# A change to a kernel

A Trainium2 kernel in Tile for eight cores. Each change is traced through the code before it is run; then its result is given, and at the end why.

## The reference

~~~python
import jax, jax.numpy as jnp
from jax import lax
import numpy as np
D_MODEL = 1024
BATCH = 1
SEQ = 256
DEPTH = 2
HGRN_HEADS = 8
HGRN_EXPAND = 128
HGRN_VDIM = 128
HGRN_KEY_WIDTH = HGRN_HEADS * HGRN_EXPAND
HGRN_VAL_WIDTH = HGRN_HEADS * HGRN_VDIM
HGRN_SCALE = HGRN_EXPAND ** -0.5
CHUNK = 64
F_MIN = 1e-6
CONV_CH = D_MODEL
CONV_K = 3
D_FF = 2816
N_EXPERTS = 8
TOP_K = 2
EPS = 1e-6
N_DENSE = (DEPTH + 1) // 2
N_MOE = DEPTH // 2
IN_SPLITS = (HGRN_KEY_WIDTH, HGRN_KEY_WIDTH, HGRN_VAL_WIDTH, HGRN_VAL_WIDTH,
             CONV_CH, CONV_CH, CONV_CH, D_MODEL, D_MODEL)
IN_WIDTH = sum(IN_SPLITS)
kernel_name = "hgrn2_shortconv_gated_merge_moe"
def rms_norm(x, w):
    xf = x.astype(jnp.float32)
    y = xf * lax.rsqrt(jnp.mean(xf * xf, axis=-1, keepdims=True) + EPS)
    return (y * w.astype(jnp.float32)).astype(x.dtype)
def split_projection(h, w):
    outs = []
    start = 0
    for width in IN_SPLITS:
        outs.append(jnp.einsum('bsd,de->bse', h, w[:, start:start + width]))
        start += width
    return outs
def hgrn2_chunk_recurrence(q, k, v, log_f):
    bsz, seq, nh, kd = q.shape
    vd = v.shape[-1]
    n_chunks = seq // CHUNK
    def to_chunks(t):
        return t.reshape(bsz, n_chunks, CHUNK, nh, t.shape[-1]).transpose(1, 0, 3, 2, 4)
    causal = jnp.tril(jnp.ones((CHUNK, CHUNK), dtype=bool))[:, :, None]
    def step(state, inp):
        qc, kc, vc, gc = inp
        cum = jnp.cumsum(gc, axis=2)
        diff = cum[:, :, :, None, :] - cum[:, :, None, :, :]
        decay = jnp.where(causal, jnp.exp(jnp.where(causal, diff, 0.0)), 0.0)
        scores = jnp.einsum('bhtk,bhtsk,bhsk->bhts', qc, decay, kc)
        o = (jnp.einsum('bhts,bhsv->bhtv', scores, vc)
             + jnp.einsum('bhtk,bhkv->bhtv', qc * jnp.exp(cum), state))
        last = cum[:, :, -1:, :]
        state = (jnp.exp(last[:, :, 0, :])[..., None] * state
                 + jnp.einsum('bhsk,bhsv->bhkv', kc * jnp.exp(last - cum), vc))
        return state, o
    s0 = jnp.zeros((bsz, nh, kd, vd), jnp.float32)
    _, o = lax.scan(step, s0, (to_chunks(q), to_chunks(k), to_chunks(v), to_chunks(log_f)))
    return o.transpose(1, 0, 3, 2, 4).reshape(bsz, seq, nh, vd)
def hybrid_mixer(h, w_in, lb, g_norm_w, conv_w, w_proj_hgrn, w_proj_conv, w_out):
    bsz, seq, _ = h.shape
    q, f_logit, i_in, g_out, b_gate, c_gate, u, gate_a, gate_b = split_projection(h, w_in)
    def heads(t):
        return t.reshape(bsz, seq, HGRN_HEADS, -1).astype(jnp.float32)
    z = heads(f_logit)
    lbh = lb.astype(jnp.float32).reshape(HGRN_HEADS, HGRN_EXPAND)
    f = lbh + (1.0 - lbh) * jax.nn.sigmoid(z)
    log_f = jnp.log(jnp.maximum(f, F_MIN))
    k = (1.0 - lbh) * jax.nn.sigmoid(-z)
    qh = jax.nn.silu(heads(q)) * HGRN_SCALE
    o = hgrn2_chunk_recurrence(qh, k, heads(i_in), log_f)
    o = rms_norm(o, g_norm_w) * jax.nn.silu(heads(g_out))
    y_a = jnp.einsum('bse,ed->bsd', o.reshape(bsz, seq, HGRN_VAL_WIDTH).astype(h.dtype), w_proj_hgrn)
    v = b_gate * u
    vp = jnp.pad(v, ((0, 0), (CONV_K - 1, 0), (0, 0)))
    conv = conv_w[0] * vp[:, 0:seq, :]
    for j in range(1, CONV_K):
        conv = conv + conv_w[j] * vp[:, j:j + seq, :]
    y_b = jnp.einsum('bse,ed->bsd', c_gate * conv, w_proj_conv)
    merged = jax.nn.sigmoid(gate_a) * y_a + jax.nn.sigmoid(gate_b) * y_b
    return jnp.einsum('bsd,de->bse', merged, w_out)
def swiglu(h, w1, w3, w2):
    a = jnp.einsum('bsd,df->bsf', h, w1)
    b = jnp.einsum('bsd,df->bsf', h, w3)
    return jnp.einsum('bsf,fd->bsd', jax.nn.silu(a) * b, w2)
def moe_swiglu(h, router_w, w1, w3, w2):
    bsz, seq, d = h.shape
    t = h.reshape(bsz * seq, d)
    logits = jnp.einsum('td,de->te', t, router_w).astype(jnp.float32)
    top_vals, top_idx = lax.top_k(logits, TOP_K)
    top_w = jax.nn.softmax(top_vals, axis=-1)
    gates = jnp.sum(jax.nn.one_hot(top_idx, N_EXPERTS, dtype=jnp.float32) * top_w[..., None], axis=1)
    gates = gates.astype(h.dtype)
    out = jnp.zeros_like(t)
    for e in range(N_EXPERTS):
        a = t @ w1[e]
        b = t @ w3[e]
        out = out + gates[:, e:e + 1] * ((jax.nn.silu(a) * b) @ w2[e])
    return out.reshape(bsz, seq, d)
def setup_float32(seed: int = 0) -> dict:
    key = jax.random.key(0)
    ks = jax.random.split(key, 20)
    nrm = lambda k, shape, fan_in: jax.random.normal(k, shape, jnp.float32) * (fan_in ** -0.5)
    gain = lambda k, shape: 1.0 + 0.05 * jax.random.normal(k, shape, jnp.float32)
    return {
        "x": jax.random.normal(ks[0], (BATCH, SEQ, D_MODEL), jnp.float32),
        "w_in": nrm(ks[1], (DEPTH, D_MODEL, IN_WIDTH), D_MODEL),
        "lower_bounds": 0.1 * jax.random.normal(ks[2], (DEPTH, HGRN_KEY_WIDTH), jnp.float32),
        "hgrn_norm_w": gain(ks[3], (DEPTH, HGRN_VDIM)),
        "conv_w": nrm(ks[4], (DEPTH, CONV_K, CONV_CH), CONV_K),
        "w_proj_hgrn": nrm(ks[5], (DEPTH, HGRN_VAL_WIDTH, D_MODEL), HGRN_VAL_WIDTH),
        "w_proj_conv": nrm(ks[6], (DEPTH, CONV_CH, D_MODEL), CONV_CH),
        "w_out": nrm(ks[7], (DEPTH, D_MODEL, D_MODEL), D_MODEL),
        "norm_mix": gain(ks[8], (DEPTH, D_MODEL)),
        "norm_ffn": gain(ks[9], (DEPTH, D_MODEL)),
        "dense_w1": nrm(ks[10], (N_DENSE, D_MODEL, D_FF), D_MODEL),
        "dense_w3": nrm(ks[11], (N_DENSE, D_MODEL, D_FF), D_MODEL),
        "dense_w2": nrm(ks[12], (N_DENSE, D_FF, D_MODEL), D_FF),
        "router_w": nrm(ks[13], (N_MOE, D_MODEL, N_EXPERTS), D_MODEL),
        "expert_w1": nrm(ks[14], (N_MOE, N_EXPERTS, D_MODEL, D_FF), D_MODEL),
        "expert_w3": nrm(ks[15], (N_MOE, N_EXPERTS, D_MODEL, D_FF), D_MODEL),
        "expert_w2": nrm(ks[16], (N_MOE, N_EXPERTS, D_FF, D_MODEL), D_FF),
        "final_norm": gain(ks[17], (D_MODEL,)),
    }
def reference_float32(x, w_in, lower_bounds, hgrn_norm_w, conv_w, w_proj_hgrn, w_proj_conv, w_out,
              norm_mix, norm_ffn, dense_w1, dense_w3, dense_w2, router_w,
              expert_w1, expert_w3, expert_w2, final_norm):
    lb_soft = jax.nn.softmax(lower_bounds.astype(jnp.float32), axis=0)
    lb_all = jnp.cumsum(lb_soft, axis=0) - lb_soft[0]
    for layer in range(DEPTH):
        h = rms_norm(x, norm_mix[layer])
        x = x + hybrid_mixer(h, w_in[layer], lb_all[layer], hgrn_norm_w[layer], conv_w[layer],
                             w_proj_hgrn[layer], w_proj_conv[layer], w_out[layer])
        h = rms_norm(x, norm_ffn[layer])
        if layer % 2 == 0:
            j = layer // 2
            x = x + swiglu(h, dense_w1[j], dense_w3[j], dense_w2[j])
        else:
            j = layer // 2
            x = x + moe_swiglu(h, router_w[j], expert_w1[j], expert_w3[j], expert_w2[j])
    return rms_norm(x, final_norm)
_drawn_inputs = setup_float32
def setup_float32(seed=0):
    import zlib
    import numpy as np
    out = dict(_drawn_inputs(seed))
    spreads = {}
    factors = {'lower_bounds': 4.987}
    for name, (base, spread) in spreads.items():
        noise = np.random.default_rng([zlib.crc32(name.encode()), seed]).standard_normal(out[name].shape)
        drawn = base * np.exp(spread * noise) if base else spread * noise
        out[name] = __import__('jax').numpy.asarray(drawn.astype(out[name].dtype))
    for name, factor in factors.items():
        out[name] = (out[name] * factor).astype(out[name].dtype)
    return out
def setup_inputs():
    return {k: jnp.asarray(v).astype(jnp.bfloat16) for k, v in setup_float32(0).items()}
def reference(**inputs):
    out = reference_float32(**{k: v.astype(jnp.float32) for k, v in inputs.items()})
    return jax.tree.map(lambda v: v.astype(jnp.bfloat16), out)
~~~

## The kernel

This version passes the check below. Parts that the changes do not touch are left out, as marked.

~~~python
import math
import numpy as np
import concourse.bass as bass
from concourse import mybir
BF = mybir.dt.bfloat16
F32 = mybir.dt.float32
H = mybir.dt.float16
AF = mybir.ActivationFunctionType
ALU = mybir.AluOpType
GROUPS = [list(range(8))]
T = 256
EPS = 1e-6
SCALE = 128 ** -0.5
ZMIN = -40.0
def input_shard_spec():
    c = ("core_a", "core_b", "hbm")
    return {
        "lower_bounds": (None, c),
        "conv_w": (None, None, c),
# ... lines 20 to 25 stand in the diff
        "expert_w1": (None, c, None, None),
        "expert_w3": (None, c, None, None),
        "expert_w2": (None, c, None, None),
    }
def kernel(tc, ins, outs):
    nc = tc.nc
    out = outs[0][0]
    pid = nc.sync.partition_id()
    pid_s = nc.scalar.partition_id()
    nc.scalar.preload_act_table_set("natural_log_exp_and_others")
    ij = np.arange(8)
    neg = np.where(ij[None, :] < ij[:, None], 0.0, -1e4).astype(np.float32)
    neg = np.broadcast_to(neg.reshape(1, 1, 64), (128, 4, 64)).reshape(128, 256)
    s_ = np.arange(64)
# ... lines 40 to 46 stand in the diff
        tc.sbuf_pool(name="wts", bufs=1),
        tc.sbuf_pool(name="act", bufs=1),
        tc.psum_pool(name="psum", bufs=8),
    ]
    cp, wp, ap, pp = [c.__enter__() for c in ctx]
    def ps(shape, dtype=F32):
        return pp.tile(shape, dtype, name="ps", tag="ps")
    wq = []
    def wload(dst, src, eng=None):
        i = (eng or nc.sync).dma_start(out=dst, in_=src)
        if len(wq) >= 3:
            tc.add_manual_dep(i.ins, wq[-3].ins.name,
                              mybir.DependencyInfo(mybir.DependencyClass.Sync, mybir.DependencyReason.DATA),
                              reason="pace")
        wq.append(i)
    xt = ap.tile([128, 2, 1024], BF, name="xt", tag="b4", bufs=6)
    nc.sync.dma_start(out=xt[:], in_=ins["x"][0].rearrange("(k p) c -> p k c", p=128))
# ... lines 64 to 70 stand in the diff
    nc.scalar.dma_start(out=cst[16:32, :], in_=ins["norm_ffn"].rearrange("l (k p) -> (l k) p", p=128))
    nc.scalar.dma_start(out=cst[32:40, :], in_=ins["final_norm"].rearrange("(k p) -> k p", p=128))
# ... lines 73 to 82 stand in the diff
        wv = ins["w_in"][l].rearrange("(k p) (g c) -> p k g c", p=128, g=9)
        for g in G_ORDER:
            t = wp.tile([128, 8, 128], BF, name="w2k", tag="w2k", bufs=14)
            wload(t[:], wv[:, :, g, bass.ds(pid * 128, 128)])
            w_in[l, g] = t
        for n in ("w_proj_conv", "w_proj_hgrn", "w_out"):
            t = wp.tile([128, 8, 128], BF, name="w2k", tag="w2k", bufs=14)
            wload(t[:], ins[n][l].rearrange("(k p) c -> p k c", p=128))
            w_pr[l, n] = t
    load_mixer(0)
    for n in ("dense_w1", "dense_w3"):
        dn[n] = wp.tile([128, 8, 352], BF, name=n)
        wload(dn[n][:], ins[n][0].rearrange("(k p) c -> p k c", p=128))
    dn["dense_w2"] = wp.tile([128, 3, 1024], BF, name="dense_w2")
    wload(dn["dense_w2"][:, 0:2], ins["dense_w2"][0, 0:256].rearrange("(k p) c -> p k c", p=128))
    wload(dn["dense_w2"][0:96, 2], ins["dense_w2"][0, 256:352])
    load_mixer(1)
# ... lines 100 to 109 stand in the diff
    dmask = cp.tile([64, 256], mybir.dt.uint16, name="dmask")
    nc.vector.tensor_copy(dmask[:], cc_[0:64, 256:512])
    idb = cp.tile([128, 128], BF, name="idb")
# ... lines 113 to 118 stand in the diff
    nc.vector.memset(rst[:], 1.0)
    nc.vector.memset(rst[:].rearrange("p (c s) -> p c s", c=4)[:, :, 0:1], 0.0)
    epsb = cp.tile([128, 1], F32, name="epsb")
    nc.vector.memset(epsb[:], EPS)
    pc = ps([128, 64], BF)
# ... lines 124 to 129 stand in the diff
    nc.scalar.activation(lbd[:, 1:2], lbd[:, 0:1], AF.Exp)
    nc.vector.tensor_scalar_add(lbd[:, 1:2], lbd[:, 1:2], 1.0)
    nc.vector.reciprocal(lbd[:, 2:3], lbd[:, 1:2])
    nc.vector.tensor_scalar(lbd[:, 3:4], lbd[:, 2:3], -1.0, 1.0, ALU.mult, ALU.add)
    lb_ap, omlb_ap = lbd[:, 2:3], lbd[:, 3:4]
    xg = ap.tile([128, 8, 256], H, name="xg", tag="xg", bufs=2)
    for h in range(2):
        pt = ps([128, 4, 256], BF)
        for k in range(4):
            for tb in range(2):
                nc.tensor.transpose(pt[:, k, tb * 128:(tb + 1) * 128],
                                    xt[:, tb, (h * 4 + k) * 128:(h * 4 + k + 1) * 128], idb[:])
        if h == 0:
            nc.vector.tensor_copy(xg[:, 0:4], pt[:])
        else:
            nc.scalar.copy(xg[:, 4:8], pt[:])
    po = ps([128, 256], BF)
    for tb in range(2):
        nc.tensor.transpose(po[:, tb * 128:(tb + 1) * 128], xo_t[:, tb, :], idb[:])
    x_own = ap.tile([128, 256], F32, name="x_own")
    nc.vector.tensor_copy(x_own[:], po[:])
    def allgather(src, tag):
        g = ap.tile([128, 8, 256], H, name=tag, tag="xg" if tag == "xg" else "b4", bufs=2 if tag == "xg" else 6)
        with tc.collective(replica_groups=GROUPS, shared_outs=[g[:]], sems=1) as c:
            (r,) = c.sems
            n = c.remote_dma_broadcast_einops(g[:], src[:], remote_sem=r, repeat="R p f -> S p R f")
            c.wait_inc(r, n, acquire=[g[:]])
        return g
    def alltoall(src, tag):
        g = ap.tile([128, 8, 256], H, name=tag, tag="b4", bufs=6)
        with tc.collective(replica_groups=GROUPS, shared_outs=[g[:]], sems=1) as c:
            (r,) = c.sems
            n = c.remote_dma_broadcast_einops(g[:], src[:], remote_sem=r, rearrange="R p S f -> S p R f")
            c.wait_inc(r, n, acquire=[g[:]])
        return g
    def bcast(t, n):
        return t.unsqueeze(1).to_broadcast([128, n, 256])
    def act_rstd(dst, src, n):
        lnt = ap.tile(list(dst.shape), F32, name="lnt", tag="lnt", bufs=2)
        nc.scalar.activation(lnt[:], src, AF.Ln, bias=epsb[:], scale=1.0 / n)
        nc.scalar.activation(dst, lnt[:], AF.Exp, scale=-0.5)
    def norm(xg, col):
        hT = ap.tile([128, 8, 256], H, name="hT")
        sq = ap.tile([128, 8, 256], BF, name="sq")
        for k in range(8):
            nc.vector.tensor_scalar_mul(hT[:, k], xg[:, k], cw[:, col + k:col + k + 1])
        for k in range(0, 8, 2):
            nc.scalar.activation(sq[:, k:k + 2], xg[:, k:k + 2], AF.Square)
        pS = ps([128, 256])
        for k in range(8):
            nc.tensor.matmul(pS[:], lhsT=ones[:], rhs=sq[:, k], start=(k == 0), stop=(k == 7))
        rstd = ap.tile([128, 256], F32, name="rstd")
        act_rstd(rstd[:], pS[:], 1024)
        return hT, sq, rstd
    def sigmoid_chain(z, sg, n):
        nc.vector.tensor_scalar_max(z, z, ZMIN)
        e = ap.tile([128, 768], F32, name="sig_e", tag="sig_e", bufs=2)
        L = e
        nc.scalar.activation(e[:, :n], z, AF.Exp, scale=-1.0)
        nc.scalar.activation(L[:, :n], e[:, :n], AF.Ln, bias=1.0)
        nc.scalar.activation(sg, L[:, :n], AF.Exp, scale=-1.0)
        return L
    def mixer(l, xg):
        hT, sq, rstd = norm(xg, 8 * l)
        def proj(g):
            p = ps([128, 256])
            for k in range(8):
                nc.tensor.matmul(p[:], lhsT=w_in[l, g][:, k, :], rhs=hT[:, k], start=(k == 0), stop=(k == 7))
            return p
        pf, pq = proj(1), proj(0)
        z = ap.tile([128, 512], F32, name="zfq")
        nc.vector.tensor_mul(z[:, 0:256], pf[:], rstd[:])
        nc.vector.tensor_mul(z[:, 256:512], pq[:], rstd[:])
        sg = ap.tile([128, 512], F32, name="sfq")
        L = sigmoid_chain(z[:], sg[:], 512)
        logf = ap.tile([128, 256], F32, name="logf", tag="t1", bufs=8)
        kt = ap.tile([128, 256], H, name="kt")
        if l == 0:
            nc.vector.tensor_scalar(logf[:], L[:, 0:256], -1.0, math.log(1e-6), ALU.mult, ALU.max)
            nc.vector.tensor_scalar(kt[:], sg[:, 0:256], -1.0, 1.0, ALU.mult, ALU.add)
        else:
            f = ap.tile([128, 256], F32, name="f", tag="t1", bufs=8)
            nc.vector.tensor_scalar(f[:], sg[:, 0:256], omlb_ap, lb_ap, ALU.mult, ALU.add)
            nc.vector.tensor_scalar(kt[:], f[:], -1.0, 1.0, ALU.mult, ALU.add)
            nc.vector.tensor_scalar_max(f[:], f[:], 1e-6)
            nc.scalar.activation(logf[:], f[:], AF.Ln)
        qh = ap.tile([128, 256], H, name="qh")
        nc.vector.scalar_tensor_tensor(qh[:], z[:, 256:512], SCALE, sg[:, 256:512], ALU.mult, ALU.mult)
        cum = ap.tile([128, 256], F32, name="cum")
        nc.vector.tensor_tensor_scan(cum[:], rst[:], logf[:], 0.0, ALU.mult, ALU.add)
        cum8 = cum[:].rearrange("p (b s) -> p b s", s=8)
        cum48 = cum[:].rearrange("p (c b s) -> p c b s", c=4, s=8)
        dM = ap.tile([128, 256], F32, name="dM", tag="t1", bufs=8)
        M = cum8[:, :, 3:4]
        nc.vector.tensor_sub(dM[:].rearrange("p (b s) -> p b s", s=8), cum8, M.to_broadcast([128, 32, 8]))
        eP = ap.tile([128, 256], BF, name="eP")
        eN = ap.tile([128, 256], BF, name="eN")
        nc.scalar.activation(eN[:], dM[:], AF.Exp, scale=-1.0)
        nc.scalar.activation(eP[:], dM[:], AF.Exp)
# ... lines 229 to 234 left out
        nc.vector.tensor_sub(ga4, Bt[:].unsqueeze(3).to_broadcast([128, 4, 8, 8]),
                             M4.unsqueeze(2).to_broadcast([128, 4, 8, 8]))
        nc.vector.tensor_add(ga[:, 0:256], ga[:, 0:256], cc_[:, 0:256])
# ... lines 238 to 241 left out
        nc.vector.tensor_sub(gb48(320), last.to_broadcast([128, 4, 8]), M4)
        nc.vector.tensor_copy(ga[:, 352:356].unsqueeze(2), last)
        ge = ap.tile([128, 360], BF, name="ge")
        nc.scalar.activation(ge[:, 0:352], ga[:, 0:352], AF.Exp)
        el = ap.tile([128, 4], F32, name="el")
        nc.scalar.activation(el[:], ga[:, 352:356], AF.Exp)
        qd = ap.tile([128, 256], BF, name="qd")
        kd = ap.tile([128, 256], BF, name="kd")
# ... lines 250 to 252 left out
        kS = ap.tile([128, 256], BF, name="kS")
        q1 = ap.tile([128, 256], BF, name="q1")
        qs = ap.tile([128, 256], BF, name="qs")
        gbc = lambda a: ge[:, a:a + 32].unsqueeze(2).to_broadcast([128, 32, 8])
# ... lines 257 to 259 left out
        kk = ap.tile([128, 4, 8, 64], BF, name="kk", tag="b4", bufs=6)
        ge4 = ge[:, 0:256].rearrange("p (c i j) -> p c i j", c=4, i=8)
        kd4 = kd[:].rearrange("p (c j s) -> p c j s", c=4, s=8)
        for c in range(4):
            nc.vector.tensor_mul(kk[:, c].rearrange("p i (j s) -> p i j s", s=8),
                                 kd4[:, c].unsqueeze(1).to_broadcast([128, 8, 8, 8]),
                                 ge4[:, c].unsqueeze(3).to_broadcast([128, 8, 8, 8]))
        pv = proj(2)
        vT = ap.tile([128, 256], H, name="vT")
        nc.vector.tensor_mul(vT[:], pv[:], rstd[:])
        pvt = ps([64, 4, 128], H)
        for c in range(4):
            nc.tensor.transpose(pvt[:, c, :], vT[:, c * 64:(c + 1) * 64], idh[:])
        V = ap.tile([64, 4, 128], H, name="V")
# ... lines 274 to 276 left out
        nc.vector.tensor_mul(zg[:, 0:256], pg[:], rstd[:])
        pb = proj(4)
        bt = ap.tile([128, 256], F32, name="bt", tag="t1", bufs=8)
        nc.vector.tensor_mul(bt[:], pb[:], rstd[:])
        pu = proj(6)
        ut = ap.tile([128, 256], F32, name="ut", tag="t1", bufs=8)
        nc.vector.tensor_mul(ut[:], pu[:], rstd[:])
        vp = ap.tile([128, 258], F32, name="vp")
        nc.gpsimd.memset(vp[:, 0:2], 0.0)
        nc.gpsimd.tensor_mul(vp[:, 2:258], bt[:], ut[:])
        pcg = proj(5)
        ct = ap.tile([128, 256], F32, name="ct", tag="t1", bufs=8)
        nc.vector.tensor_mul(ct[:], pcg[:], rstd[:])
        cv = ap.tile([128, 256], F32, name="cv", tag="t1", bufs=8)
        cwj = lambda j: cw[:, 42 + 3 * l + j:43 + 3 * l + j]
        nc.vector.tensor_scalar_mul(cv[:], vp[:, 0:256], cwj(0))
        nc.vector.scalar_tensor_tensor(cv[:], vp[:, 1:257], cwj(1), cv[:], ALU.mult, ALU.add)
        nc.vector.scalar_tensor_tensor(cv[:], vp[:, 2:258], cwj(2), cv[:], ALU.mult, ALU.add)
        ccm = ap.tile([128, 256], H, name="ccm")
        nc.vector.tensor_mul(ccm[:], cv[:], ct[:])
        ccg = allgather(ccm, "ccg")
        pga = proj(7)
        nc.vector.tensor_mul(zg[:, 256:512], pga[:], rstd[:])
        pgb = proj(8)
        nc.vector.tensor_mul(zg[:, 512:768], pgb[:], rstd[:])
        sgg = ap.tile([128, 768], F32, name="sgg")
        pA = ps([64, 4, 64])
        for c in range(4):
            for i in range(8):
                nc.tensor.matmul(pA[:, c, 8 * i:8 * i + 8], lhsT=kk[:, c, i, :],
                                 rhs=q1[:, c * 64 + 8 * i:c * 64 + 8 * i + 8],
                                 start=(c == 0 and i == 0), stop=(c == 3 and i == 7))
        pB = ps([64, 4, 64])
        for c in range(4):
            nc.tensor.matmul(pB[:, c, :], lhsT=kd[:, c * 64:(c + 1) * 64], rhs=qd[:, c * 64:(c + 1) * 64],
                             start=(c == 0), stop=(c == 3))
        sc = ap.tile([64, 4, 64], H, name="sc")
        nc.vector.tensor_copy(sc[:], pA[:])
        nc.vector.copy_predicated(sc[:], dmask[:].rearrange("p (c s) -> p c s", c=4), pB[:])
        pk = ps([64, 3, 128], BF)
        for c in range(3):
            nc.tensor.transpose(pk[:, c, :], kS[:, c * 64:(c + 1) * 64], idb[:])
        kST = ap.tile([64, 3, 128], BF, name="kST")
        nc.scalar.copy(kST[:], pk[:])
        pD = ps([128, 3, 128])
        for c in range(3):
            nc.tensor.matmul(pD[:, c, :], lhsT=kST[:, c, :], rhs=V[:, c, :], start=(c == 0), stop=(c == 2))
        Sf = ap.tile([128, 2, 128], F32, name="Sf")
        Sb = ap.tile([128, 3, 128], H, name="Sb")
        nc.vector.tensor_copy(Sf[:, 0], pD[:, 0])
        nc.vector.scalar_tensor_tensor(Sf[:, 1], Sf[:, 0], el[:, 1:2], pD[:, 1], ALU.mult, ALU.add)
        nc.vector.scalar_tensor_tensor(Sb[:, 2], Sf[:, 1], el[:, 2:3], pD[:, 2], ALU.mult, ALU.add)
        nc.scalar.copy(Sb[:, 0:2], Sf[:])
        pO = ps([128, 256])
        for c in range(4):
            nc.tensor.matmul(pO[:, c * 64:(c + 1) * 64], lhsT=V[:, c, :], rhs=sc[:, c, :],
                             start=(c == 0), stop=False)
        for c in range(1, 4):
            nc.tensor.matmul(pO[:, c * 64:(c + 1) * 64], lhsT=Sb[:, c - 1, :], rhs=qs[:, c * 64:(c + 1) * 64],
                             start=False, stop=(c == 3))
        o2 = ap.tile([128, 256], BF, name="o2")
        nc.scalar.activation(o2[:], pO[:], AF.Square)
        pN = ps([128, 256])
        nc.tensor.matmul(pN[:], lhsT=ones[:], rhs=o2[:], start=True, stop=True)
        ro = ap.tile([128, 256], F32, name="ro", tag="t1", bufs=8)
        act_rstd(ro[:], pN[:], 128)
        sigmoid_chain(zg[:], sgg[:], 768)
        sgw = ap.tile([128, 256], F32, name="sgw", tag="t1", bufs=8)
        nc.vector.scalar_tensor_tensor(sgw[:], zg[:, 0:256], cw[:, 40 + l:41 + l], sgg[:, 0:256], ALU.mult, ALU.mult)
        on = ap.tile([128, 256], F32, name="on", tag="t1", bufs=8)
        nc.vector.tensor_mul(on[:], pO[:], ro[:])
        om = ap.tile([128, 256], H, name="om")
        nc.vector.tensor_mul(om[:], on[:], sgw[:])
        og = allgather(om, "og")
        def mm8(w, g):
            p = ps([128, 256])
            for k in range(8):
                nc.tensor.matmul(p[:], lhsT=w[:, k, :], rhs=g[:, k], start=(k == 0), stop=(k == 7))
            return p
        pyb = mm8(w_pr[l, "w_proj_conv"], ccg)
        mb = ap.tile([128, 256], F32, name="mb", tag="t1", bufs=8)
        nc.vector.tensor_mul(mb[:], pyb[:], sgg[:, 512:768])
        pya = mm8(w_pr[l, "w_proj_hgrn"], og)
        ma = ap.tile([128, 256], F32, name="ma", tag="t1", bufs=8)
        nc.vector.tensor_mul(ma[:], pya[:], sgg[:, 256:512])
        mm = ap.tile([128, 256], H, name="mm")
        nc.vector.tensor_add(mm[:], ma[:], mb[:])
# ... lines 364 to 386 stand in the diff
        for r in range(8):
            nc.tensor.matmul(py[:], lhsT=idh[:], rhs=yr[:, r], start=(r == 0), stop=(r == 7))
        nc.vector.tensor_add(x_own[:], x_own[:], py[:])
        xb = ap.tile([128, 256], H, name="xb")
        nc.vector.tensor_copy(xb[:], x_own[:])
        return allgather(xb, "xg")
    xg = mixer(0, xg)
    hT, sq, rstd = norm(xg, 16)
    gf = ap.tile([128, 3, 256], H, name="gf")
    for fb in range(3):
        n = 128 if fb < 2 else 96
        pab = []
        for nm in ("dense_w1", "dense_w3"):
            p = ps([128, 256])
            for k in range(8):
                nc.tensor.matmul(p[0:n], lhsT=dn[nm][:, k, fb * 128:fb * 128 + n], rhs=hT[:, k],
                                 start=(k == 0), stop=(k == 7))
            pab.append(p)
        swiglu_block(pab[0], pab[1], rstd, gf[0:n, fb], n)
    ysend = ap.tile([128, 8, 256], H, name="ysend", tag="b4", bufs=6)
    for d in range(8):
        p = ps([128, 256])
        for fb in range(3):
            n = 128 if fb < 2 else 96
            nc.tensor.matmul(p[:], lhsT=dn["dense_w2"][0:n, fb, d * 128:(d + 1) * 128], rhs=gf[0:n, fb],
                             start=(fb == 0), stop=(fb == 2))
        if d % 2:
            nc.scalar.copy(ysend[:, d], p[:])
# ... lines 415 to 492 stand in the diff
~~~

## The check

Each version is built for the chip and then run in the instruction-level simulator with its race detector on. The run must end, and the outputs must be finite and agree with the reference within bounds. A version can fail by a data race, a semaphore race, a deadlock, NaN or inf, wrong values, a read of memory that it has not written, or a refusal by the build. The simulator fills memory that was never written with NaN and refuses most reads of bytes that still belong to an earlier tile. Tile gives a tile its slot at its first write; tiles of one tag take their slots in the order in which the code first writes them, while other ready work may be reordered; a deadlock over slots is found when the kernel is built.

## Change 1, to the kernel above

~~~diff
--- before.py
+++ after.py
@@ -20,6 +20,7 @@
         "w_proj_hgrn": (None, None, c),
         "w_proj_conv": (None, None, c),
         "w_out": (None, None, c),
+        "router_w": (None, c, None),
         "dense_w1": (None, None, c),
         "dense_w3": (None, None, c),
         "dense_w2": (None, c, None),
@@ -40,7 +41,9 @@
     dm = ((s_[:, None] // 8 == s_[None, :] // 8) & (s_[:, None] <= s_[None, :])).astype(np.float32)
     dm = np.broadcast_to(np.tile(dm[:, None, :], (2, 4, 1)).reshape(128, 256), (128, 256))
     ident = np.eye(128, dtype=np.float32)
-    consts = np.concatenate([neg, dm, ident], axis=1).astype(np.float32)
+    tri = np.triu(np.ones((128, 128), np.float32), 1)
+    iota = np.broadcast_to(np.arange(256, dtype=np.float32)[None, :], (128, 256))
+    consts = np.concatenate([neg, dm, ident, tri, iota], axis=1).astype(np.float32)
     cdram = nc.inline_tensor(np.ascontiguousarray(consts))
     ctx = [
         tc.sbuf_pool(name="const", bufs=1),
@@ -64,7 +67,7 @@
     xo_t = ap.tile([128, 2, 128], BF, name="xo_t")
     cst = cp.tile([64, 128], BF, name="cst")
     nc.vector.memset(cst[:], 0.0)
-    cc_ = cp.tile([128, 640], F32, name="cc_")
+    cc_ = cp.tile([128, 1024], F32, name="cc_")
     nc.scalar.dma_start(out=cc_[:], in_=cdram[:])
     nc.scalar.dma_start(out=xo_t[:], in_=ins["x"][0].rearrange("(k p) c -> p k c", p=128)[:, :, bass.ds(pid_s * 128, 128)])
     nc.scalar.dma_start(out=cst[0:16, :], in_=ins["norm_mix"].rearrange("l (k p) -> (l k) p", p=128))
@@ -73,10 +76,13 @@
     nc.scalar.dma_start(out=cst[40:42, :], in_=ins["hgrn_norm_w"][:, :])
     nc.scalar.dma_start(out=cst[42:48, :], in_=ins["conv_w"].rearrange("l j c -> (l j) c"))
     nc.scalar.dma_start(out=cst[48:50, :], in_=ins["lower_bounds"][:, :])
-    rw = cp.tile([128, 8, 16], BF, name="rw")
-    rview = ins["router_w"][0].rearrange("(k p) e -> p k e", p=128)
-    nc.scalar.dma_start(out=rw[:, :, 0:8], in_=rview)
-    nc.scalar.dma_start(out=rw[:, :, 8:9], in_=rview[:, :, bass.ds(pid_s, 1)])
+    nc.scalar.dma_start(out=cst[50:51, :], in_=ins["norm_ffn"][1:2, bass.ds(pid_s * 128, 128)])
+    rw = cp.tile([128, 8], BF, name="rw")
+    nc.scalar.dma_start(out=rw[:], in_=ins["router_w"][0])
+    oneh = cp.tile([128, 8], F32, name="oneh")
+    nc.scalar.dma_start(out=oneh[:], in_=cdram[bass.ds(pid_s, 1), 512:520].to_broadcast([128, 8]))
+    fwb = cp.tile([128, 128], BF, name="fwb")
+    nc.scalar.dma_start(out=fwb[:], in_=ins["final_norm"][bass.ds(pid_s * 128, 128)].unsqueeze(0).to_broadcast([128, 128]))
     G_ORDER = [1, 0, 2, 3, 4, 6, 5, 7, 8]
     w_in, w_pr, dn = {}, {}, {}
     def load_mixer(l):
@@ -100,10 +106,10 @@
     ew = {}
     for j in range(11):
         for n in ("expert_w1", "expert_w3"):
-            t = wp.tile([128, 8, 256], BF, name="w4k", tag="w4k", bufs=15)
+            t = wp.tile([128, 8, 256], BF, name="w4k", tag="w4k", bufs=14)
             wload(t[:], ins[n][0, 0].rearrange("(k p) c -> p k c", p=128)[:, :, j * 256:(j + 1) * 256])
             ew[n, j] = t
-        t = wp.tile([128, 2, 1024], BF, name="w4k", tag="w4k", bufs=15)
+        t = wp.tile([128, 2, 1024], BF, name="w4k", tag="w4k", bufs=14)
         wload(t[:], ins["expert_w2"][0, 0, j * 256:(j + 1) * 256, :].rearrange("(k p) c -> p k c", p=128))
         ew["expert_w2", j] = t
     neg_t = cc_[:, 0:256].rearrange("p (c i j) -> p c i j", c=4, i=8)
@@ -113,6 +119,14 @@
     nc.vector.tensor_copy(idb[:], cc_[:, 512:640])
     idh = cp.tile([128, 128], H, name="idh")
     nc.vector.tensor_copy(idh[:], cc_[:, 512:640])
+    idf = cc_[:, 512:640]
+    iot = cc_[:, 768:1024]
+    trih = cp.tile([128, 128], H, name="trih")
+    nc.vector.tensor_copy(trih[:], cc_[:, 640:768])
+    onesh = cp.tile([128, 128], H, name="onesh")
+    nc.vector.memset(onesh[:], 1.0)
+    onef = cp.tile([128, 1], F32, name="onef")
+    nc.vector.memset(onef[:], 1.0)
     ones = cp.tile([128, 128], BF, name="ones")
     nc.vector.memset(ones[:], 1.0)
     rst = cp.tile([128, 256], F32, name="rst")
@@ -124,6 +138,8 @@
     nc.tensor.transpose(pc[:, 0:64], cst[0:64, :], idb[0:64, 0:64])
     cw = cp.tile([128, 64], F32, name="cw")
     nc.vector.tensor_copy(cw[:], pc[:])
+    rwn = cp.tile([128, 8], F32, name="rwn")
+    nc.vector.tensor_scalar_mul(rwn[:], rw[:], cw[:, 50:51])
     lbd = cp.tile([128, 4], F32, name="lbd")
     nc.vector.tensor_sub(lbd[:, 0:1], cw[:, 48:49], cw[:, 49:50])
     nc.vector.tensor_scalar_min(lbd[:, 0:1], lbd[:, 0:1], 80.0)
@@ -364,23 +380,19 @@
         mg = allgather(mm, "mg")
         pw = mm8(w_pr[l, "w_out"], mg)
         nc.vector.tensor_add(x_own[:], x_own[:], pw[:])
+        if l == 1:
+            return None
         xb = ap.tile([128, 256], H, name="xb")
         nc.vector.tensor_copy(xb[:], x_own[:])
         return allgather(xb, "xg")
     def swiglu_block(pa, pb, rstd, gdst, n):
-        za = ap.tile([128, 256], F32, name="za", tag="za", bufs=2)
-        zb = ap.tile([128, 256], F32, name="zb", tag="zb", bufs=2)
-        sgt = ap.tile([128, 256], F32, name="sgt", tag="sgt", bufs=2)
+        za = ap.tile([128, 256], F32, name="za", tag="t1", bufs=8)
+        zb = ap.tile([128, 256], F32, name="zb", tag="t1", bufs=8)
         nc.vector.tensor_mul(za[0:n], pa[0:n], rstd[0:n])
         nc.vector.tensor_mul(zb[0:n], pb[0:n], rstd[0:n])
-        zc = ap.tile([128, 256], F32, name="zc", tag="zc", bufs=2)
-        nc.vector.tensor_scalar_max(zc[0:n], za[0:n], ZMIN)
-        e = ap.tile([128, 768], F32, name="sig_e", tag="sig_e", bufs=2)
-        nc.scalar.activation(e[0:n, 0:256], zc[0:n], AF.Exp, scale=-1.0)
-        nc.scalar.activation(e[0:n, 256:512], e[0:n, 0:256], AF.Ln, bias=1.0)
-        nc.scalar.activation(sgt[0:n], e[0:n, 256:512], AF.Exp, scale=-1.0)
-        nc.gpsimd.tensor_mul(za[0:n], za[0:n], zb[0:n])
-        nc.vector.tensor_mul(gdst, za[0:n], sgt[0:n])
+        sl = ap.tile([128, 256], F32, name="sl", tag="t1", bufs=8)
+        nc.scalar.activation(sl[0:n], za[0:n], AF.Silu)
+        nc.vector.tensor_mul(gdst, sl[0:n], zb[0:n])
     def reduce_own(ysend):
         yr = alltoall(ysend, "yr")
         py = ps([128, 256])
@@ -415,78 +427,175 @@
         else:
             nc.vector.tensor_copy(ysend[:, d], p[:])
     xg = reduce_own(ysend)
-    xg = mixer(1, xg)
-    hT, sq, rstd = norm(xg, 24)
-    pr = ps([128, 2, 16])
-    first = True
-    for tb in range(2):
-        for k in range(8):
-            nc.tensor.matmul(pr[:, tb, 0:9], lhsT=hT[:, k, tb * 128:(tb + 1) * 128], rhs=rw[:, k, 0:9],
-                             start=first, stop=False)
-            first = False
-        for k in range(8):
-            nc.tensor.matmul(pr[:, tb, 9:10], lhsT=sq[:, k, tb * 128:(tb + 1) * 128], rhs=ones[:, 0:1],
-                             start=False, stop=(tb == 1 and k == 7))
+    mixer(1, xg)
+    MW = 148
+    msg = ap.tile([128, 2, MW], H, name="msg")
+    nc.vector.memset(msg[:], 0.0)
+    xsq = ap.tile([128, 256], F32, name="xsq", tag="t1", bufs=8)
+    nc.scalar.activation(xsq[:], x_own[:], AF.Square)
+    ptk = ps([128, 2, 128])
+    for tb in range(2):
+        nc.tensor.transpose(ptk[:, tb], x_own[:, tb * 128:(tb + 1) * 128], idf)
+    plg = ps([128, 2, 16])
+    for tb in range(2):
+        nc.tensor.matmul(plg[:, tb, 0:8], lhsT=x_own[:, tb * 128:(tb + 1) * 128], rhs=rwn[:], start=(tb == 0), stop=False)
+        nc.tensor.matmul(plg[:, tb, 8:9], lhsT=xsq[:, tb * 128:(tb + 1) * 128], rhs=onef[:], start=False, stop=(tb == 1))
+    nc.vector.tensor_copy(msg[:, :, 0:128], ptk[:])
+    msgf = msg[:].rearrange("p b c -> p (b c)").bitcast(F32).rearrange("p (b c) -> p b c", b=2)
+    nc.vector.tensor_copy(msgf[:, :, 64:73], plg[:, :, 0:9])
+    x1t = ap.tile([128, 2, 128], F32, name="x1t")
+    nc.scalar.copy(x1t[:], ptk[:])
+    def allgather_msg(src, w, tag):
+        g = ap.tile([128, 8, 2 * MW], H, name=tag, tag="xk", bufs=1)
+        gv = g[:, :, 0:2 * w]
+        with tc.collective(replica_groups=GROUPS, shared_outs=[g[:]], sems=1) as c:
+            (r,) = c.sems
+            n = c.remote_dma_broadcast_einops(gv, src, remote_sem=r, repeat="R p f -> S p R f")
+            c.wait_inc(r, n, acquire=[g[:]])
+        return gv
+    xk = allgather_msg(msg[:].rearrange("p b c -> p (b c)"), MW, "xk")
+    xk4 = xk.rearrange("p r (b c) -> p r b c", b=2)
+    xkf = xk.bitcast(F32).rearrange("p r (b c) -> p r b c", b=2)
+    ls = ap.tile([128, 2, 9], F32, name="ls")
+    nc.vector.tensor_reduce(ls[:], xkf[:, :, :, 64:73].rearrange("p r b c -> p b c r"), mybir.AxisListType.X, ALU.add)
     rt = ap.tile([128, 2], F32, name="rt")
-    act_rstd(rt[:].unsqueeze(2), pr[:, :, 9:10], 1024)
-    lg = ap.tile([128, 2, 9], F32, name="lg")
+    act_rstd(rt[:].unsqueeze(2), ls[:, :, 8:9], 1024)
     m8 = ap.tile([128, 2, 8], F32, name="m8")
     for tb in range(2):
-        nc.vector.tensor_scalar_mul(lg[:, tb], pr[:, tb, 0:9], rt[:, tb:tb + 1])
-        nc.vector.max(m8[:, tb], lg[:, tb, 0:8])
+        nc.vector.max(m8[:, tb], ls[:, tb, 0:8])
+    lmul = ap.tile([128, 2, 8], F32, name="lmul")
+    nc.vector.tensor_mul(lmul[:], ls[:, :, 0:8], oneh[:].unsqueeze(1).to_broadcast([128, 2, 8]))
     gw = ap.tile([128, 8, 2], F32, name="gw")
-    m0, m1, lo = m8[:, :, 0], m8[:, :, 1], lg[:, :, 8]
-    nc.vector.tensor_sub(gw[:, 0], m1, m0)
-    nc.scalar.activation(gw[:, 1], gw[:, 0], AF.Exp)
-    nc.vector.tensor_scalar_add(gw[:, 2], gw[:, 1], 1.0)
-    nc.vector.reciprocal(gw[:, 3], gw[:, 2])
-    nc.vector.tensor_mul(gw[:, 4], gw[:, 1], gw[:, 3])
-    nc.vector.tensor_tensor(gw[:, 5], lo, m0, ALU.is_equal)
-    nc.vector.tensor_tensor(gw[:, 6], lo, m1, ALU.is_equal)
-    nc.vector.tensor_mul(gw[:, 5], gw[:, 5], gw[:, 3])
-    nc.vector.tensor_mul(gw[:, 6], gw[:, 6], gw[:, 4])
-    gate = ap.tile([128, 2], BF, name="gate")
-    nc.vector.tensor_max(gate[:], gw[:, 5], gw[:, 6])
-    pgt = ps([128, 256])
-    for tb in range(2):
-        nc.tensor.matmul(pgt[:, tb * 128:(tb + 1) * 128], lhsT=gate[:, tb:tb + 1].to_broadcast([128, 128]),
-                         rhs=idb[:], start=(tb == 0), stop=(tb == 1))
-    gbc_ = ap.tile([128, 256], F32, name="gbc_")
-    nc.vector.tensor_copy(gbc_[:], pgt[:])
-    acc = [ps([128, 2, 256]) for _ in range(4)]
+    lo = gw[:, 0]
+    nc.vector.tensor_reduce(lo, lmul[:], mybir.AxisListType.X, ALU.add)
+    m0, m1 = m8[:, :, 0], m8[:, :, 1]
+    selh = ap.tile([128, 2], H, name="selh")
+    nc.vector.tensor_tensor(selh[:], lo, m1, ALU.is_ge)
+    nc.vector.tensor_add(gw[:, 1], m0, m1)
+    nc.vector.scalar_tensor_tensor(gw[:, 2], lo, -2.0, gw[:, 1], ALU.mult, ALU.add)
+    nc.vector.tensor_mul(gw[:, 2], gw[:, 2], rt[:])
+    nc.vector.tensor_scalar_min(gw[:, 2], gw[:, 2], 80.0)
+    nc.scalar.activation(gw[:, 3], gw[:, 2], AF.Exp)
+    nc.vector.tensor_scalar_add(gw[:, 3], gw[:, 3], 1.0)
+    nc.vector.reciprocal(gw[:, 4], gw[:, 3])
+    nc.vector.tensor_mul(gw[:, 5], gw[:, 4], selh[:])
+    nc.vector.tensor_mul(gw[:, 6], rt[:], selh[:])
+    ppos = ps([128, 4])
+    nc.tensor.matmul(ppos[:, 0:1], lhsT=trih[:], rhs=selh[:, 0:1], start=True, stop=False)
+    nc.tensor.matmul(ppos[:, 1:2], lhsT=onesh[:], rhs=selh[:, 0:1], start=False, stop=False)
+    nc.tensor.matmul(ppos[:, 1:2], lhsT=trih[:], rhs=selh[:, 1:2], start=False, stop=False)
+    nc.tensor.matmul(ppos[:, 2:3], lhsT=onesh[:], rhs=selh[:, 0:1], start=False, stop=False)
+    nc.tensor.matmul(ppos[:, 2:3], lhsT=onesh[:], rhs=selh[:, 1:2], start=False, stop=True)
+    pos = ap.tile([128, 4], F32, name="pos")
+    nc.vector.tensor_copy(pos[:, 0:3], ppos[:, 0:3])
+    cnt = ap.tile([128, 2], mybir.dt.int32, name="cnt")
+    nc.vector.tensor_scalar_max(cnt[:, 0:1], pos[:, 2:3], 64.0)
+    tmpc = ap.tile([128, 1], F32, name="tmpc")
+    nc.vector.tensor_scalar(tmpc[:], pos[:, 2:3], 128.5, 511.0, ALU.is_gt, ALU.mult)
+    nc.vector.tensor_scalar_add(cnt[:, 1:2], tmpc[:], 1.0)
+    n1 = nc.tensor.value_load(cnt[0:1, 0:1], min_val=64, max_val=256)
+    n2 = nc.tensor.value_load(cnt[0:1, 1:2], min_val=1, max_val=512)
+    r1, r2 = nc.tensor.shape_register(0), nc.tensor.shape_register(1)
+    mv = nc.tensor.move_shape([r1, r2], [[(1, n1)], [(1, n2)]])
+    def after_mv(i):
+        tc.add_manual_dep(i.ins, mv.ins.name,
+                          mybir.DependencyInfo(mybir.DependencyClass.NoSync, mybir.DependencyReason.DATA), reason="shape")
+    S = ap.tile([128, 2, 256], H, name="S")
+    Sg = ap.tile([128, 2, 256], H, name="Sg")
+    for tb in range(2):
+        nc.vector.tensor_scalar(S[:, tb], iot, pos[:, tb:tb + 1], gw[:, 6, tb:tb + 1], ALU.is_equal, ALU.mult)
+    he = ap.tile([128, 8, 256], BF, name="he", tag="b4", bufs=6)
+    for kp in range(4):
+        pgt = ps([128, 2, 256])
+        for i in range(2):
+            for tb in range(2):
+                nc.tensor.matmul(pgt[:, i], lhsT=xk4[:, 2 * kp + i, tb, 0:128], rhs=S[:, tb],
+                                 start=(i == 0 and tb == 0), stop=(i == 1 and tb == 1))
+        for i in range(2):
+            k = 2 * kp + i
+            nwk = cw[:, 24 + k:25 + k]
+            if i == 0:
+                nc.vector.tensor_scalar_mul(he[:, k], pgt[:, i], nwk)
+            else:
+                nc.scalar.mul(he[:, k], pgt[:, i], nwk)
+    for tb in range(2):
+        nc.vector.tensor_scalar(Sg[:, tb], iot, pos[:, tb:tb + 1], gw[:, 5, tb:tb + 1], ALU.is_equal, ALU.mult)
+    pst = ps([128, 2, 256], H)
+    for tb in range(2):
+        for sb_ in range(2):
+            nc.tensor.transpose(pst[:, sb_, tb * 128:(tb + 1) * 128], Sg[:, tb, sb_ * 128:(sb_ + 1) * 128], idh[:])
+    SgT = ap.tile([128, 2, 256], H, name="SgT")
+    nc.vector.tensor_copy(SgT[:], pst[:])
+    acc = [ps([128, 512]) for _ in range(4)]
+    for t in acc:
+        nc.vector.memset(t[:], 0.0)
+    pab = [ps([128, 2, 256]) for _ in range(3)]
+    for t in pab:
+        nc.vector.memset(t[:], 0.0)
+    dyn = lambda a, r: a.shape_from_register(r)
     for j in range(11):
-        for s in range(2):
-            pab = []
-            for nm in ("expert_w1", "expert_w3"):
-                p = ps([128, 256])
+        for s_i in range(2):
+            fb = 2 * j + s_i
+            pt = pab[fb % 3]
+            for w_i, nm in enumerate(("expert_w1", "expert_w3")):
                 for k in range(8):
-                    nc.tensor.matmul(p[:], lhsT=ew[nm, j][:, k, s * 128:(s + 1) * 128], rhs=hT[:, k],
-                                     start=(k == 0), stop=(k == 7))
-                pab.append(p)
-            ge_ = ap.tile([128, 256], H, name="ge_", tag="ge_", bufs=3)
-            swiglu_block(pab[0], pab[1], rstd, ge_[:], 128)
-            for d in range(8):
-                nc.tensor.matmul(acc[d // 2][:, d % 2], lhsT=ew["expert_w2", j][:, s, d * 128:(d + 1) * 128],
-                                 rhs=ge_[:], start=(j == 0 and s == 0 and d % 2 == 0),
-                                 stop=(j == 10 and s == 1 and d % 2 == 1))
+                    after_mv(nc.tensor.matmul(dyn(pt[:, w_i], r1), lhsT=ew[nm, j][:, k, s_i * 128:(s_i + 1) * 128],
+                                              rhs=dyn(he[:, k], r1), start=(k == 0 and w_i == 0), stop=(k == 7 and w_i == 1)))
+            sl = ap.tile([128, 256], F32, name="sl", tag="t1", bufs=8)
+            nc.scalar.activation(sl[:], pt[:, 0], AF.Silu)
+            ge_ = ap.tile([128, 256], BF, name="ge_", tag="ge_", bufs=3)
+            nc.vector.tensor_mul(ge_[:], sl[:], pt[:, 1])
+            w2 = ew["expert_w2", j]
+            for dh in range(2):
+                nc.tensor.matmul(acc[dh][:], lhsT=ge_[:, 0:128], rhs=w2[:, s_i, dh * 512:(dh + 1) * 512],
+                                 start=(fb == 0), stop=(fb == 21))
+            for dh in range(2):
+                after_mv(nc.tensor.matmul(dyn(acc[2 + dh][:], r2), lhsT=ge_[:, 128:256],
+                                          rhs=dyn(w2[:, s_i, dh * 512:(dh + 1) * 512], r2),
+                                          start=(fb == 0), stop=(fb == 21)))
+    yb = ap.tile([128, 2, 1024], H, name="yb", tag="b4", bufs=6)
+    for i in range(4):
+        if i % 2:
+            nc.scalar.copy(yb[:, i // 2, (i % 2) * 512:(i % 2 + 1) * 512], acc[i][:])
+        else:
+            nc.vector.tensor_copy(yb[:, i // 2, (i % 2) * 512:(i % 2 + 1) * 512], acc[i][:])
     ysend = ap.tile([128, 8, 256], H, name="ysend", tag="b4", bufs=6)
-    for d in range(8):
-        nc.vector.tensor_mul(ysend[:, d], acc[d // 2][:, d % 2], gbc_[:])
-    xg = reduce_own(ysend)
-    hT, sq, rstd = norm(xg, 32)
-    pr2 = ps([128, 2, 1])
-    for tb in range(2):
-        for k in range(8):
-            nc.tensor.matmul(pr2[:, tb], lhsT=sq[:, k, tb * 128:(tb + 1) * 128], rhs=ones[:, 0:1],
-                             start=(tb == 0 and k == 0), stop=(tb == 1 and k == 7))
+    for dp in range(4):
+        p = ps([128, 2, 256])
+        for i in range(2):
+            d = 2 * dp + i
+            for sb_ in range(2):
+                nc.tensor.matmul(p[:, i], lhsT=yb[:, sb_, d * 128:(d + 1) * 128], rhs=SgT[:, sb_],
+                                 start=(i == 0 and sb_ == 0), stop=(i == 1 and sb_ == 1))
+        if dp % 2:
+            nc.scalar.copy(ysend[:, 2 * dp:2 * dp + 2], p[:])
+        else:
+            nc.vector.tensor_copy(ysend[:, 2 * dp:2 * dp + 2], p[:])
+    yr = alltoall(ysend, "yr")
+    pfin = ps([128, 2, 128])
+    for tb in range(2):
+        for r in range(8):
+            nc.tensor.matmul(pfin[:, tb], lhsT=yr[:, r, tb * 128:(tb + 1) * 128], rhs=idh[:],
+                             start=(r == 0 and tb == 0), stop=(r == 7 and tb == 1))
+    fin = ap.tile([128, 2, 128], F32, name="fin", tag="t1", bufs=8)
+    nc.vector.tensor_add(fin[:], x1t[:], pfin[:])
+    msg2 = ap.tile([128, 2, 132], H, name="msg2")
+    nc.vector.memset(msg2[:, :, 128:132], 0.0)
+    m2f = msg2[:].rearrange("p b c -> p (b c)").bitcast(F32).rearrange("p (b c) -> p b c", b=2)
+    fsq = ap.tile([128, 2, 128], F32, name="fsq", tag="t1", bufs=8)
+    for tb in range(2):
+        nc.scalar.activation(fsq[:, tb], fin[:, tb], AF.Square, accum_out=m2f[:, tb, 64:65])
+    nc.vector.tensor_mul(msg2[:, :, 0:128], fin[:], fwb[:].unsqueeze(1).to_broadcast([128, 2, 128]))
+    xf = allgather_msg(msg2[:].rearrange("p b c -> p (b c)"), 132, "xf")
+    xf4 = xf.rearrange("p r (b c) -> p r b c", b=2)
+    xff = xf.bitcast(F32).rearrange("p r (b c) -> p r b c", b=2)
+    fs = ap.tile([128, 2, 1], F32, name="fs")
+    nc.vector.tensor_reduce(fs[:], xff[:, :, :, 64:65].rearrange("p r b c -> p b c r"), mybir.AxisListType.X, ALU.add)
     rf = ap.tile([128, 2], F32, name="rf")
-    act_rstd(rf[:].unsqueeze(2), pr2[:], 1024)
+    act_rstd(rf[:].unsqueeze(2), fs[:], 1024)
     ot = ap.tile([128, 2, 1024], BF, name="ot", tag="b4", bufs=6)
     for tb in range(2):
-        po_ = ps([128, 1024], H)
-        for k in range(8):
-            nc.tensor.transpose(po_[:, k * 128:(k + 1) * 128], hT[:, k, tb * 128:(tb + 1) * 128], idh[:])
-        nc.vector.tensor_scalar_mul(ot[:, tb], po_[:], rf[:, tb:tb + 1])
+        nc.vector.tensor_scalar_mul(ot[:, tb].rearrange("p (r c) -> p r c", r=8), xf4[:, :, tb, 0:128], rf[:, tb:tb + 1])
         nc.sync.dma_start(out=out[tb * 128:(tb + 1) * 128, :], in_=ot[:, tb])
     for c in reversed(ctx):
         c.__exit__(None, None, None)
~~~

### Trace

1. Hunks in order.
 - `router_w` becomes sharded on dim 1.
 - The constants grow to 1024 columns (tri at 640, iota at 768).
 - `cc_` widens.
 - `cst` row 50, `rw` [128,8], `oneh` and `fwb` are loaded.
 - Tag w4k goes from 15 to 14 slots.
 - `idf`, `iot`, `trih`, `onesh`, `onef` and `rwn` are new.
 - `mixer` returns None for layer 1.
 - `swiglu_block` uses Silu and tag t1.
 - The MoE tail is rewritten: a message allgather, routing, compaction, matmuls with a register shape, scatter, alltoall, and a second message allgather on tag xk with one buffer.

2. Constants and loads. The columns are 256+256+128+128+256 = 1024, which matches `cc_`. `oneh` reads row pid, columns 512:520, the identity's first eight columns, so it is a one-hot of pid. `cst[50:51, :]` is written after the memset, and the transpose of `cst[0:64, :]` turns it into `cw[:, 50:51]`. The norm_ffn rows for layer 1 sit at 16+8 = 24 to 31, which is what `cw[:, 24 + k:25 + k]` reads. With the new spec a core's `router_w[0]` is [128,8], the size of `rw`. Its channels are those of `x_own`, which was loaded at `pid_s * 128`.

3. Space.
 - Saved: one w4k slot 4096, za/zb/sgt/zc 8192, gbc_ 1024, rw 240, together 13552, besides small lg and gate.
 - Added: cc_ 1536, oneh 32, fwb 256, trih 256, onesh 256, onef 32, rwn 32, msg 592 (608 if padded), xk 4736, x1t/S/Sg/SgT 4096, msg2 528 (544), and seven small tiles near 320. This comes to about 12.7 KB.
 - The total does not grow.

4. Does w4k with 14 slots deadlock? There are 33 tiles, three per j. Loads 0 to 13 fill j=0..3 and two of j=4. Load 14 needs j=0's w1, which is freed once `fb` 0 and 1 have used it. `wload` paces load i on load i-3, which is earlier. The printed work queued on sync after these is only the output store. The loop consumes in load order, so it closes.

5. t1 slots. In `swiglu_block` za, zb and sl are three live of eight. `xsq` comes after mixer(1), whose temporaries have ended. In the expert loop only `sl` is taken, and later `fin` and `fsq`. No long-lived tile holds t1, since `x1t` has its own name.

6. Router partials. `plg` first writes [0, 0:8] with start=True, which clears the bank's bits. [0,8], [1,0:8] and [1,8] follow with start=False onto clear bits and overwrite, as the Trainium skill's PSUM page describes. Operands are both F32. `ptk` is an F32 transpose with an F32 identity into F32. The vector and scalar copies of `ptk` read one bank, and Tile serializes two engines on a bank.

7. Message layout. `msg` is 296 halves, or 148 words, 74 per tb. Words 64:73 are halves 128:146, outside the 0:128 payload, and 146:148 hold the memset zero. On receipt `xkf` splits 148 words into two of 74, so 64:73 matches. The reduction over r gives full logits and the full sum of squares for every token.

8. Does xf overwrite xk while it is read? Both use tag xk with one slot. xf's collective is written after the `he` matmuls and `ls`, the readers of xk, and its data comes from `fin`, which depends on them locally. A faster peer's write is a separate matter: it also needs this core's alltoall contribution, since `pfin` sums all r of `yr`. This core's `ysend` depends on `he` through the expert matmuls, and `he` is the last reader of xk. That chain orders even remote writes behind local reads.

9. The second message has w=132, so `gv` is columns 0:264 of a 296 pitch. `xff` has 66 words per tb and reads word 64, halves 128:130. The memset covers 128:132 and the accumulator output writes word 64 in F32, so nothing sent is unwritten. Columns 264:296 are never read.

10. Gates. `lo` is a sum of one value and seven zeros, so it is exactly one of the reduced logits and `is_ge m1` selects exactly the top two. m0+m1-2lo is m1-m0 for the winner and m0-m1 for the runner-up. Times `rt`, then 1/(1+exp), this is the two-way softmax. Max on unscaled logits is safe since rt is positive.

11. Positions. `trih` is 1 where column exceeds row, so as lhsT it gives an exclusive prefix. `ppos` column 0 starts the bank; column 1 overwrites with the tb=0 total, then adds the tb=1 prefix; column 2 gets both totals. Column 3 is unread. Unselected tokens repeat a position but `gw[:, 6]` and `gw[:, 5]` are zero there.

12. Register shapes. `cnt` column 0 is max(count,64), within 64..256. Column 1 is 512 if count>128.5, else 0+1 = 1. Both fit the given bounds. Each dynamic matmul is queued behind `mv` by `after_mv` on one engine. `pos` and `cnt` are ordinary tiles, tracked for `value_load`.

13. Are stale PSUM columns read? Each `pab` tile is memset whole, and matmuls write columns 0..n1-1 of each half. Silu and the product read all 256: the rest stay 0, as a start clears bits and not data. fb 0, 1, 2 use tiles 0, 1, 2; fb 3 returns to tile 0 and starts with w_i=0,k=0; half 1 finds clear bits and overwrites. At fb 21, tile 0 does the same. n1 never changes. In `acc[2]` with n2=1 one column accumulates products of ge_ columns 128:256, all zero, and the others keep the memset 0.

14. Banks: 4 `acc` plus 3 `pab` is 7 of 8. `pgt`, `pst` and `ppos` are drained before or beside them. The scatter's `p` uses the eighth and freed slots. Nothing waits circularly.

15. Compute layout. `pgt` is channel by slot, and `he` is scaled by rt through S. `acc` is slot by 512 channels, and `yb[:, i // 2, (i % 2) * 512...]` agrees. `SgT` is slot by token, so `p` is channel by token and the alltoall sends block d to core d. `pfin` contracts channels against the identity, giving token by channel like `x1t`. The final scale broadcasts along r in channel order.

16. Operand legality. No vector instruction takes two PSUM inputs, and nothing on GpSimd touches PSUM. Pointer scalars are F32. Silu against the preloaded set needs a table switch; the Trainium skill's ScalarE page says a back end pass puts a load before each activation that needs one. The simulator's Silu is not shown.

17. Weighing. No printed line fails. The riskiest new access is the full-width read of `pt` after partial writes, closed by `nc.vector.memset(t[:], 0.0)` over `pab`. The residual risk lies in builder support for the register shape and in the partly written shared output. The forecast is a pass.

Verdict before the run: it passes the check (chance of passing: 77 in 100).

### Result

The version produced NaN or inf.

~~~text
concourse.bass_interp.WorkerFailure: Worker process crashed during simulation: 2 (exit code 1), 3 (exit code 1), 4 (exit code 1), 5 (exit code 1), 6 (exit code 1), 7 (exit code 1), 8 (exit code 1)
Worker 2 raised bass_rust.NonfiniteError: msg_1133 has 76 nan elements, 0.2005912162162162%
(The other workers' errors are in this exception's `raised`, and on stderr.)
~~~

## Trying a fix

The message reports 76 NaN elements in `msg_1133`, worker 2's line; 76 at 0.2005912% is 37888 elements, exactly 128 x 2 x 148, so the whole `msg` was examined as fp16. `nc.vector.tensor_copy(msgf[:, :, 64:73], plg[:, :, 0:9])` puts 128 x 2 x 9 = 2304 float32 words into it. The lower half of such a word is mantissa bits; read as fp16 its exponent is all ones about once in 32, near 72 words, almost always a NaN. The sums need not be wrong: the change declares and sends float32 bits as H. One repair is a declared type in which every word is finite. Float32 supplies it: two finite fp16 values in one word never give an all-ones float32 exponent. `msg2`, which carries a float32 sum from `accum_out`, and the receiving tile have the same slip, so all three are declared F32.

~~~diff
--- before.py
+++ after.py
@@ -430,5 +430,5 @@
     mixer(1, xg)
     MW = 148
-    msg = ap.tile([128, 2, MW], H, name="msg")
+    msg = ap.tile([128, 2, MW // 2], F32, name="msg")
     nc.vector.memset(msg[:], 0.0)
     xsq = ap.tile([128, 256], F32, name="xsq", tag="t1", bufs=8)
@@ -441,17 +441,17 @@
         nc.tensor.matmul(plg[:, tb, 0:8], lhsT=x_own[:, tb * 128:(tb + 1) * 128], rhs=rwn[:], start=(tb == 0), stop=False)
         nc.tensor.matmul(plg[:, tb, 8:9], lhsT=xsq[:, tb * 128:(tb + 1) * 128], rhs=onef[:], start=False, stop=(tb == 1))
-    nc.vector.tensor_copy(msg[:, :, 0:128], ptk[:])
-    msgf = msg[:].rearrange("p b c -> p (b c)").bitcast(F32).rearrange("p (b c) -> p b c", b=2)
-    nc.vector.tensor_copy(msgf[:, :, 64:73], plg[:, :, 0:9])
+    msgh = msg[:].rearrange("p b c -> p (b c)").bitcast(H).rearrange("p (b c) -> p b c", b=2)
+    nc.vector.tensor_copy(msgh[:, :, 0:128], ptk[:])
+    nc.vector.tensor_copy(msg[:, :, 64:73], plg[:, :, 0:9])
     x1t = ap.tile([128, 2, 128], F32, name="x1t")
     nc.scalar.copy(x1t[:], ptk[:])
     def allgather_msg(src, w, tag):
-        g = ap.tile([128, 8, 2 * MW], H, name=tag, tag="xk", bufs=1)
-        gv = g[:, :, 0:2 * w]
+        g = ap.tile([128, 8, MW], F32, name=tag, tag="xk", bufs=1)
+        gv = g[:, :, 0:w]
         with tc.collective(replica_groups=GROUPS, shared_outs=[g[:]], sems=1) as c:
             (r,) = c.sems
             n = c.remote_dma_broadcast_einops(gv, src, remote_sem=r, repeat="R p f -> S p R f")
             c.wait_inc(r, n, acquire=[g[:]])
-        return gv
+        return g[:].bitcast(H)[:, :, 0:2 * w]
     xk = allgather_msg(msg[:].rearrange("p b c -> p (b c)"), MW, "xk")
     xk4 = xk.rearrange("p r (b c) -> p r b c", b=2)
@@ -580,11 +580,11 @@
     fin = ap.tile([128, 2, 128], F32, name="fin", tag="t1", bufs=8)
     nc.vector.tensor_add(fin[:], x1t[:], pfin[:])
-    msg2 = ap.tile([128, 2, 132], H, name="msg2")
-    nc.vector.memset(msg2[:, :, 128:132], 0.0)
-    m2f = msg2[:].rearrange("p b c -> p (b c)").bitcast(F32).rearrange("p (b c) -> p b c", b=2)
+    msg2 = ap.tile([128, 2, 66], F32, name="msg2")
+    nc.vector.memset(msg2[:, :, 64:66], 0.0)
+    m2h = msg2[:].rearrange("p b c -> p (b c)").bitcast(H).rearrange("p (b c) -> p b c", b=2)
     fsq = ap.tile([128, 2, 128], F32, name="fsq", tag="t1", bufs=8)
     for tb in range(2):
-        nc.scalar.activation(fsq[:, tb], fin[:, tb], AF.Square, accum_out=m2f[:, tb, 64:65])
-    nc.vector.tensor_mul(msg2[:, :, 0:128], fin[:], fwb[:].unsqueeze(1).to_broadcast([128, 2, 128]))
+        nc.scalar.activation(fsq[:, tb], fin[:, tb], AF.Square, accum_out=msg2[:, tb, 64:65])
+    nc.vector.tensor_mul(m2h[:, :, 0:128], fin[:], fwb[:].unsqueeze(1).to_broadcast([128, 2, 128]))
     xf = allgather_msg(msg2[:].rearrange("p b c -> p (b c)"), 132, "xf")
     xf4 = xf.rearrange("p r (b c) -> p r b c", b=2)
~~~

Both messages and the receive tile keep their bytes, offsets and sizes: 148 and 132 words per partition and sender. Every word sent is a finite float32, whether a real sum or two finite halves, and the half views read only payload. The new risk is the narrowing `bitcast(H)` and the later return to F32. The routing, register-shaped matmuls and second gather have not yet run, so a hidden fault may show. A pass is the likelier outcome. Chance of passing: 75 in 100.

The patched version passed the check.

The pass confirms that a float32 declaration of `msg`, `msg2` and `g` lets the kernel through the check, and that both bitcast directions build. It tests no hunk alone, so the need for the `msg2` lines is not proven, and the patched version was not run on a chip. Offsets, sizes and bytes sent are unchanged, so the patch only quiets the check. It gives up no overlap and no part of the change.

## Why change 1 failed

The deciding rule comes from the message, and the pass agrees with it: `msg` was tested for NaN as float16, the type in which it is declared and sent, not in the float32 type of the view that wrote the sums. The run does not separate the declared type from the type of the sending access. The instruction is not named; likely it is the send.

Before the change no printed line put float32 bits under a float16 name: `ccm`, `om`, `mm` and `xb` were written as the float16 values that their gathers sent.

Only the checker objects. On a chip the float32 values would arrive intact: the Trainium skill's DMA page makes a plain copy a memcpy, and the receiver reads those words through `xkf` as float32.

The trace in hindsight. Step 7 is where the fault was passed over. It checked that "Words 64:73 are halves 128:146" and that `xkf` splits them the same way. It settled where the bytes lie and never asked what they look like in the type through which the send reads them.

That the checker reads `msg` as float16 is known from the message, but the printed code showed the pattern: `msg` was declared `H`, `msgf` was a `bitcast(F32)` of it, and the send took `msg[:].rearrange("p b c -> p (b c)")`, still float16. With that many mantissa halves, a run with none looking like NaN was practically impossible.

Step 9 made the same omission for `accum_out=m2f[:, tb, 64:65]` inside a float16 `msg2`: 256 words, so about eight such patterns. The failing run did not reach it, and the patched version declares that tile float32 too. Step 17's "No printed line fails." was therefore false, and it named the reads of `pt` as the riskiest access, which neither run bears out.

To carry over. When a change packs float32 words into a float16 tile through a bitcast, ask in which type each later access, sends included, reads them, since low halves look like NaN about once in 32. Declaring the tile float32 and viewing finite float16 data inside it avoids that.
